# A change to a kernel

A Trainium2 kernel in raw Bass. Each change is traced through the code before it is run; then its result is given, and at the end why.

## The inputs

From the reference program:

~~~python
D_MODEL = 1024
BATCH = 1
SEQ = 256
DEPTH = 1
D_MIX = D_MODEL
MLA_HEADS = 8
MLA_NOPE = 64
MLA_ROPE = 32
MLA_V = 64
MLA_Q_RANK = 384
MLA_KV_RANK = 256
ROPE_BASE = 10000.0
MOBA_HEADS = 8
MOBA_HEAD_DIM = 64
MOBA_BLOCK = 256
MOBA_TOPK = 3
Q_BLOCK = 128
D_FF = 2816
FFN_RES = 0.5
EPS = 1e-6
NEG_INF = -1e30
IN_SPLITS = (MLA_Q_RANK, MLA_KV_RANK, MLA_ROPE,
             MOBA_HEADS * MOBA_HEAD_DIM, MOBA_HEADS * MOBA_HEAD_DIM, MOBA_HEADS * MOBA_HEAD_DIM)
D_IN = sum(IN_SPLITS)
D_CAT = MLA_HEADS * MLA_V + MOBA_HEADS * MOBA_HEAD_DIM
DEPTH_2 = 2
CHUNK = 64
N_MIXERS = 4
NORM_EPS = 1e-6
PLE_DIM = 256
SSD_D_INNER = 2 * D_MODEL
SSD_HEAD_DIM = 64
SSD_HEADS = SSD_D_INNER // SSD_HEAD_DIM
SSD_GROUPS = 4
SSD_HEADS_PER_GROUP = SSD_HEADS // SSD_GROUPS
SSD_STATE = 128
SSD_CONV = 4
SSD_CONV_DIM = SSD_D_INNER + 2 * SSD_GROUPS * SSD_STATE
SSD_IN_DIM = SSD_D_INNER + SSD_CONV_DIM + SSD_HEADS
RET_HEADS = 4
RET_QK_DIM = D_MODEL // RET_HEADS
DIFF_HEADS = 8
def setup_inputs(seed=0):
    out = dict(first_inputs(seed))
    for name, value in second_inputs(seed + 1).items():
        if name != "x":
            out[name + "_2"] = value
    return out
def setup_inputs(seed=0):
    import zlib
    import numpy as np
    out = dict(_drawn_inputs(seed))
    spreads = {}
    factors = {'ffn1_norm': 4.05,
     'mix_norm': 4.4,
     'mla_q_norm': 8.0,
     'mla_kv_norm': 8.0,
     'ffn2_norm': 5.013,
     'ffn_norm_2': 5.385,
     'ple_norm_2': 5.606,
     'ret_norm_2': 3.23}
    for name, (base, spread) in spreads.items():
        noise = np.random.default_rng([zlib.crc32(name.encode()), seed]).standard_normal(out[name].shape)
        drawn = base * np.exp(spread * noise) if base else spread * noise
        out[name] = __import__('jax').numpy.asarray(drawn.astype(out[name].dtype))
    for name, factor in factors.items():
        out[name] = (out[name] * factor).astype(out[name].dtype)
    return out
~~~

## The kernel

This version passes the check below. Parts that the changes do not touch are left out, as marked.

~~~python
from contextlib import ExitStack
import numpy as np
import concourse.bass as bass
from concourse import mybir
ALU = mybir.AluOpType
ACT = mybir.ActivationFunctionType
AX_X = mybir.AxisListType.X
F32 = mybir.dt.float32
F32R = mybir.dt.float32r
I32 = mybir.dt.int32
U32 = mybir.dt.uint32
P = 128
S = 256
NT = S // P
D = 1024
KD = D // P
# ... lines 17 to 19 left out
BANK = 512
FF = 2816
PAIRS = FF // (2 * P)
UNIT = 2048
RING = 4
HIGHS = 3
# ... lines 26 to 29 left out
LATENT = Q_RANK + KV_RANK + ROPE
# ... lines 31 to 36 left out
SSD_HEADS, SSD_GROUPS, SSD_P = 32, 4, 64
HEADS_OF_GROUP = SSD_HEADS // SSD_GROUPS
SSD_RING = 4
TURN_BANKS = ((0, 1, 6, 7, 2, 3, 4, 5), (4, 5, 6, 7, 0, 1, 2, 3))
# ... lines 41 to 43 left out
GROUP = DI // SSD_GROUPS
# ... lines 45 to 57 left out
PEER_HEADS, KEYS, TOPK = 8, 128, 16
SLOTS = 8
ROWS = NT * PEER_HEADS
DIAGS = 4
EARLY_HEADS = 2
EARLY_ROWS = 8
HEAD_AT = {2: 1, 3: 13, 4: 25, 5: 40, 6: 56, 7: 72}
# ... lines 65 to 70 stand in the diff
C_INV = C_MASKT + TRI
C_IOTA = C_INV + HALF
# ... lines 73 to 78 left out
(N_FFN1, N_MIX, N_FFN2, N_FINAL1, N_SSD, N_PEER0, N_PLE0, N_RET, N_PEER1, N_PLE1, N_FINAL) = range(11)
T_OF = {n: i for i, n in enumerate((N_FFN1, N_MIX, N_FFN2, N_SSD, N_PEER0, N_PLE0, N_RET, N_PEER1, N_PLE1))}
ROW_OF = {n: i for i, n in enumerate((N_FINAL1, N_PEER0, N_PEER1, N_FINAL))}
(E_FFN1, E_MIX, E_FFN2, E_SSD, E_RET) = range(5)
BUSY_BEFORE = {N_FFN1: 3, N_MIX: 3, N_FFN2: 3, N_SSD: 10}
# ... lines 84 to 92 stand in the diff
H_OF = {N_MIX: 1, N_FFN2: 2, N_FINAL1: 3, N_PEER0: 4, N_PLE0: 5, N_RET: 6, N_PEER1: 7, N_PLE1: 8, N_FINAL: 9}
U_FFN = 3 * PAIRS
U_MIX = 3 + 4 + 2 + 2 + 1 + 4
U_SSD = 1 + CONV_PAIRS + 8 + 8
U_PEER = 1 + 8
U_PLE = 4 + 1
U_RET = 8 + 8 + 8 + 8
A_FFN1 = 0
A_MIX = A_FFN1 + U_FFN
# ... lines 102 to 104 left out
A_PLE0 = A_PEER0 + U_PEER
A_RET = A_PLE0 + U_PLE
A_PEER1 = A_RET + U_RET
A_PLE1 = A_PEER1 + U_PEER
UNITS = A_PLE1 + U_PLE
WHOLE = (A_PEER0 + 1, A_PEER1 + 1)
# ... lines 111 to 116 stand in the diff
    c[:, C_ID:C_ID + P] = i == j
    c[:, C_TRI:C_TRI + P] = i <= j
# ... lines 119 to 141 left out
def build(nc, x, pos_row, pos_col, consts_d, ret_consts_d, vecs_d, gains_d, gain_cols_d, wide_d, units_d, conv_d, pt_d, uv0, uv1, out):
    with ExitStack() as ctx:
        def sb(name, shape, dt=F32):
            return ctx.enter_context(nc.sbuf_tensor(name, shape, dt))
        def sem(name):
            return ctx.enter_context(nc.semaphore(name))
# ... lines 148 to 151 left out
        bank = [ctx.enter_context(nc.psum_tensor(f"bank{i}", [P, BANK], F32)) for i in range(8)]
        h = sb("h", [P, NT, D])
        xn = sb("xn", [P, NT, D])
        xT = (sb("xT_hi", [P, KD, S], F32R),
              sb("xT_lo", [P, KD, S], F32R))
        lw, w_lo = twins("lw", [P, RING, UNIT])
        w_hi = sb("w_hi", [P, HIGHS, UNIT], F32R)
# ... lines 159 to 183 left out
        ARENA = 23808
        arena, arena_rounded = twins("arena", [P, ARENA])
# ... lines 186 to 198 left out
        at = [0]
# ... lines 200 to 222 left out
        at = [at_k]
# ... lines 224 to 227 left out
        at = [at_soft]
# ... lines 229 to 241 left out
        at = [0]
# ... lines 243 to 266 left out
        at = [0]
# ... lines 268 to 279 left out
        at = [0]
# ... lines 281 to 283 left out
        score = region(at, "score", ROWS + 1, 2 * KEYS)
# ... lines 285 to 288 left out
        q_rows = diag.rearrange("p (t e) c -> p t (e c)", t=NT)
        keys = wide[:, :].rearrange("p (r k) -> p r k", k=KEYS)
# ... lines 291 to 296 stand in the diff
        top_f = sb("top_f", [P, 2, TOPK])
        sel_s = sb("sel_s", [P, TOPK])
# ... lines 299 to 318 left out
        gain_loaded = [sem(f"gain_loaded{i}") for i in range(2)]
        wide_loaded = sem("wide_loaded")
# ... lines 321 to 328 stand in the diff
        stored = sem("stored")
        dve_order = sem("dve_order")
# ... lines 331 to 338 left out
        tile_dve = sem("tile_dve")
        first_tile = sem("first_tile")
        gate_first = sem("gate_first")
# ... lines 342 to 416 left out
        rv_act = sem("rv_act")
        rv_dve = sem("rv_dve")
# ... lines 419 to 444 left out
        pg_ready = sem("pg_ready")
# ... lines 446 to 450 left out
        def wait_h(eng, n, t):
            if n == N_FFN1:
                eng.wait_ge(x_loaded[t], 16)
            elif n == N_SSD:
                eng.wait_ge(normed, 2 * N_FINAL1 + t + 1)
            else:
                eng.wait_ge(h_ready, 2 * (H_OF[n] - 1) + t + 1)
# ... lines 458 to 460 left out
        def _(sp):
            def load_unit(u, slot, stored=0):
                sp.dma_start(lw[:, slot, :], units_d[u + stored]).then_inc(lw_loaded[slot], 16)
# ... lines 464 to 469 left out
            def load_units(first, end, stored=0):
                turns = (end - first) // RING
                if turns:
                    with sp.Fori(0, turns) as i:
                        for u in range(first, first + RING):
                            sp.wait_ge(lw_used, RING * i + (u - RING + 1))
                            load_unit(RING * i + u, u % RING, stored)
                for u in range(first + turns * RING, end):
                    sp.wait_ge(lw_used, u - RING + 1)
# ... lines 479 to 483 left out
            for layer, first in enumerate((A_PLE0 + 1, A_PLE1 + 1)):
# ... lines 485 to 495 left out
                sp.wait_ge(row_landed[SLOTS - 2], 16 * (layer + 1) * (ROWS * TOPK // SLOTS))
                loaded = first
            load_units(loaded, UNITS)
            for t in range(NT):
                sp.wait_ge(normed, 2 * N_FINAL + t + 1)
# ... lines 501 to 503 left out
        def _(pool):
            def gathers(layer):
                table = (uv0, uv1)[layer]
                done = layer * ROWS * TOPK
                def two_rows(pair):
                    for par in range(2):
                        if pair == 0 and par == 0:
                            pool.wait_ge(expert_early, layer + 1)
                        else:
                            pool.wait_ge(expert_ready, layer * (ROWS + 1) + 2 * pair + par + 1)
                        for k in range(TOPK):
                            if (pair, par, k) == (0, 0, EARLY_ROWS):
                                pool.wait_ge(expert_ready, layer * (ROWS + 1) + 1)
                            slot = k % SLOTS
                            pool.wait_ge(slot_free, done + SLOTS * layer + (2 * pair + par) * TOPK + k + 1)
# ... lines 519 to 523 left out
                for pair in range(ROWS // 2):
# ... lines 525 to 529 left out
            for t in range(NT):
                nc.gpsimd.tensor_tensor(
                    y[:, t, :].rearrange("p (h c) -> p h c", c=SSD_P), xs[:, t, :].rearrange("p (h c) -> p h c", c=SSD_P),
# ... lines 533 to 538 stand in the diff
        def peer_rows(rows):
            for pair in range(ROWS // 2):
                rows(2 * pair, 2 * TOPK * pair)
# ... lines 542 to 549 left out
        def _(act):
# ... lines 551 to 555 left out
            def copy(o, i):
                return nc.scalar.activation(o, i, ACT.Copy)
            units_split = [0]
# ... lines 559 to 572 stand in the diff
                        high_part(u)
                units_split[0] = max(units_split[0], min(last, UNITS))
            def multiplied(n, ahead=AHEAD):
                split(n + ahead)
                act.wait_ge(lw_used, n)
            def load_gain(n):
                act.dma_start(gain[:, ROW_OF[n] % 2, :], gains_d[ROW_OF[n]].partition_broadcast(P)).then_inc(gain_loaded[ROW_OF[n] % 2], 16)
            def square_root_table(i):
                nc.scalar.activation(warm[:, i:i + 1], ident[:, 0:1], ACT.Sqrt)
            def norm(n, ahead=0):
# ... lines 583 to 588 left out
                for t in range(NT):
# ... lines 590 to 592 left out
                    nc.scalar.activation(rt[:, t:t + 1], ss[:, t:t + 1], ACT.Sqrt, bias=eps, scale=1.0 / D).then_inc(root_ready, 1)
# ... lines 594 to 604 left out
            def sigmoid_table(i):
                nc.scalar.activation(warm[:, i:i + 1], ident[:, 0:1], ACT.Sigmoid)
            def root_tile(n, t):
# ... lines 608 to 610 left out
                nc.scalar.activation(rt[:, t:t + 1], ss[:, t:t + 1], ACT.Sqrt, bias=eps, scale=1.0 / D).then_inc(root_ready, 1)
            def high_tile(n, t, ks=range(KD)):
                for k in ks:
                    half, at = k // HALF_KD, k % HALF_KD
                    if at == 0:
                        act.wait_ge(tile_turned, 2 * TILE_NO[n, t] + half + 1)
                    ins = nc.scalar.activation(xT[0][:, k, t * P:(t + 1) * P], bank[TILE_BANKS[n][t][half]][:, at * P:(at + 1) * P],
                                               ACT.Identity, scale=gain_col[:, T_OF[n], k:k + 1])
                    if at == HALF_KD - 1:
                        ins.then_inc(tile_act, 1)
            def ffn(f):
                first = (A_FFN1, A_FFN2)[f]
                def silu(j, i=0):
                    act.wait_ge(lw_used, i * 12 + (first + (3 * j + 1 if j else 2)))
# ... lines 625 to 643 left out
            def attention():
                multiplied(A_MIX + 3)
                copy(u1[:, 0, 0:LATENT // 2], bank[0][:, 0:LATENT // 2])
                copy(u1[:, 0, LATENT // 2:], bank[1][:, 0:LATENT // 2]).then_inc(latent_act, 1)
                def mqk_copy(i):
                    multiplied(A_MIX + 3 + i + 1)
                    copy(mqkT[:, 2 * i:2 * i + 2, :], bank[4 + i][:, :].rearrange("p (k s) -> p k s", s=S)).then_inc(mqk_act, 1)
# ... lines 651 to 726 left out
            def ssd():
# ... lines 728 to 781 left out
                def silu(c):
                    act.wait_ge(z_ready, NT * (c + 1))
                    for t in range(NT):
                        part = z[:, t, c * BANK:(c + 1) * BANK]
# ... lines 786 to 813 left out
            def retention():
# ... lines 815 to 823 left out
                def silu(i):
                    for t in range(NT):
                        nc.scalar.activation(rgate[:, t, i * BANK:(i + 1) * BANK], bank[2 * (i % 2) + t][:, :], ACT.Silu).then_inc(rg_ready, 1)
# ... lines 827 to 837 left out
                act.wait_ge(lw_used, A_RET + 24)
                silu(RET_HEADS - 1)
                group_turn(1)
            def peer(layer):
                first = (A_PEER0, A_PEER1)[layer]
                def queries(i):
# ... lines 844 to 846 left out
                    copy(pqT[:, i % 2], bank[4 + i % 2][:, :].rearrange("p (k s) -> p k s", s=S)).then_inc(pq_act, 1)
                def scores(i):
                    act.wait_ge(score_done, 8 * layer + i + 1)
                    src = bank[6 + i % 2][:, :].rearrange("p (t k) -> p t k", t=NT)
                    for t in ((slice(0, NT),) if i < 7 else (slice(0, 1), slice(1, 2))):
                        dst = score[:, 0:ROWS, :].rearrange("p (t r) k -> p t r k", t=NT)[:, t, i, :]
                        copy(dst, src[:, t, :]).then_inc(score_act, 1)
                def softmax_exp(row):
                    act.wait_ge(sel_ready, row + (layer * (ROWS + 1) + 1))
                    nc.scalar.activation(exps[:, :], sel_s[:, :], ACT.Exp, bias=neg_top[:, 0:1],
                                         accum_out=exp_sum[:, 0:1]).then_inc(exp_ready, 1)
                def first_query(t):
                    if t == 0:
                        act.wait_ge(q_done, layer + 1)
                    else:
                        act.wait_ge(lw_used, first + 2)
                    copy(q_rows[:, t, :], bank[(0, 7)[t]][:, 0:2 * KEYS]).then_inc(q_copied, 1)
# ... lines 864 to 873 left out
                copy(score[:, PEER_HEADS, :], bank[6][:, 2 * KEYS:4 * KEYS]).then_inc(score_act, 1)
# ... lines 875 to 877 left out
                def beside(slot):
# ... lines 879 to 887 left out
                    if slot == PROJ_AT - 8:
                        split((A_PLE0, A_PLE1)[layer] + 1)
                        act.wait_ge(pt_loaded, 16 * (layer + 1))
                        copy(pT[0], pt_whole).then_inc(pT_high, 1)
# ... lines 892 to 895 left out
                def two_rows(row, slot):
                    for par in range(2):
                        for k in range(TOPK):
                            act.wait_ge(dot_done, (layer * ROWS + row + par) * TOPK + k + 1)
                            nc.scalar.activation(act_h[par][:, k:k + 1], hid[par][:, k:k + 1], ACT.Gelu).then_inc(gelu_done, 1)
                            beside(slot + par * TOPK + k)
                            if k == 7:
                                softmax_exp(row + par + 1)
                peer_rows(two_rows)
            def ple(layer):
                n, first = (N_PLE0, N_PLE1)[layer], (A_PLE0, A_PLE1)[layer] + 1
                def sigmoid(c, t):
                    if t == 0:
                        act.wait_ge(gate_first, 2 * layer + c + 1)
# ... lines 910 to 944 stand in the diff
            norm(N_FFN1, A_FFN1 + 1)
            act.dma_start(consts[:, C_FIRST:], consts_d[:, C_FIRST:]).then_inc(others_loaded, 16)
# ... lines 947 to 950 left out
            load_gain(N_FINAL1)
            load_gain(N_PEER0)
# ... lines 953 to 957 left out
            norm(N_FINAL1)
            norm(N_SSD)
# ... lines 960 to 966 stand in the diff
            ple(1)
        @block.vector
        def _(dve):
            n_dve = [0]
            V = nc.vector
            def link(ins):
                n_dve[0] += 1
# ... lines 974 to 991 stand in the diff
                    if u not in WHOLE:
                        low_part(u)
                units_split[0] = max(units_split[0], min(last, UNITS))
            def multiplied(n):
                split(n + AHEAD)
                dve.wait_ge(lw_used, n)
# ... lines 998 to 1000 left out
            def norm(n, ahead=0):
# ... lines 1002 to 1011 left out
                                               ALU.mult, ALU.mult).then_inc(normed, 1)
                if n != N_FFN1:
# ... lines 1014 to 1020 stand in the diff
                            split(ahead)
                        dve.wait_ge(xT_act, 4 * WHOLE_NO[n] + b + 1)
                        for e in range(2):
                            k = 2 * b + e
                            ins = V.scalar_tensor_tensor(xT[1][:, k, :], bank[TURN_BANK + b][:, e * S:(e + 1) * S], gain_col[:, T_OF[n], k:k + 1],
                                                         xT[0][:, k, :].bitcast(F32), ALU.mult, ALU.subtract)
                        ins.then_inc(xT_dve, 1)
            def scale_tile(n, t):
                dve.wait_ge(root_ready, NT * n + t + 1)
                link(V.reciprocal(rs[:, t:t + 1], rt[:, t:t + 1]))
                if n == N_FINAL:
                    if t == 0:
                        wait_gain(dve, n)
                    V.scalar_tensor_tensor(xn[:, t, :], h[:, t, :], rs[:, t:t + 1], gain[:, ROW_OF[n] % 2, :],
                                           ALU.mult, ALU.mult).then_inc(normed, 1)
                else:
                    V.tensor_scalar(xn[:, t, :], h[:, t, :], rs[:, t:t + 1], None, ALU.mult).then_inc(normed, 1)
            def low_tile(n, t, ks=range(KD)):
                for k in ks:
                    half, at = k // HALF_KD, k % HALF_KD
                    if at == 0:
                        dve.wait_ge(tile_act, 2 * TILE_NO[n, t] + half + 1)
                    ins = V.scalar_tensor_tensor(xT[1][:, k, t * P:(t + 1) * P], bank[TILE_BANKS[n][t][half]][:, at * P:(at + 1) * P],
                                                 gain_col[:, T_OF[n], k:k + 1], xT[0][:, k, t * P:(t + 1) * P].bitcast(F32),
                                                 ALU.mult, ALU.subtract)
                    if at == HALF_KD - 1:
                        ins.then_inc(tile_dve, 1)
# ... lines 1048 to 1050 left out
            def add_to_h(sources, scale=None, last=True):
                for i, (b, t, c) in enumerate(sources):
                    part = h[:, t, c:c + BANK]
# ... lines 1054 to 1065 left out
            def ffn(f):
                first = (A_FFN1, A_FFN2)[f]
                def hidden(j, i=0):
# ... lines 1069 to 1078 left out
                    V.tensor_tensor(hT[1][:, j % 2], h_full[:, :, :], hT[0][:, j % 2].bitcast(F32), ALU.subtract).then_inc(hT_ready, 1)
# ... lines 1080 to 1211 left out
            def group_norm(m, g, src, gate):
# ... lines 1213 to 1216 left out
                for t in range(NT):
                    part = src[:, t, g * GROUP:(g + 1) * GROUP]
# ... lines 1219 to 1252 left out
            def ssd():
# ... lines 1254 to 1270 left out
                def cums():
# ... lines 1272 to 1274 left out
                    both, low = slice(0, 2 * SSD_HEADS), slice(SSD_HEADS, 2 * SSD_HEADS)
# ... lines 1276 to 1306 left out
                def carry(g):
                    part = slice(g * GROUP, (g + 1) * GROUP)
# ... lines 1309 to 1314 left out
                def gate_y(g, tiles=range(NT)):
# ... lines 1316 to 1319 left out
                    for t in tiles:
                        part = y[:, t, g * GROUP:(g + 1) * GROUP]
# ... lines 1322 to 1376 left out
            def peer(layer):
# ... lines 1378 to 1382 left out
                def sums(of, n):
                    half = n // EARLY_ROWS
# ... lines 1385 to 1491 left out
                def weigh(row, par):
                    dve.wait_ge(exp_ready, row + (layer * (ROWS + 1) + 1))
                    V.reciprocal(exp_inv[:, :], exp_sum[:, :]).then_inc(top_order, 1)
                    dve.wait_ge(top_order, order(row, 27))
                    V.tensor_scalar(weight[par][:, :], exps[:, :], exp_inv[:, 0:1], None, ALU.mult).then_inc(top_order, 1)
                def picked(row, n):
                    dve.wait_ge(top_order, order(row, n))
                def spread(s, par, k):
                    dve.wait_ge(gelu_done, s + (layer * ROWS * TOPK + 1))
                    dve.wait_ge(slot_free, s + (layer * ROWS * TOPK + SLOTS * (layer + 1) - DIAGS + 1))
                    V.tensor_scalar(diag[:, k % DIAGS, :], ident, act_h[par][:, k:k + 1], weight[par][:, k:k + 1],
                                    ALU.mult, ALU.mult).then_inc(diag_ready, 1)
# ... lines 1504 to 1509 left out
                def beside(slot):
# ... lines 1511 to 1515 left out
                    if slot == PROJ_AT - 5:
                        dve.wait_ge(pT_high, layer + 1)
                        V.tensor_tensor(pT[1], pt_whole, pT[0].bitcast(F32), ALU.subtract).then_inc(pT_low, 1)
# ... lines 1519 to 1526 left out
                def add_tile(tile):
                    dve.wait_ge(slot_free, (layer + 1) * SLOTS + (layer * NT + tile + 1) * PEER_HEADS * TOPK)
                    add_to_h([(2 * tile + c, tile, c * BANK) for c in range(2)])
                def two_rows(first, slots):
                    tile = first // PEER_HEADS
                    for par in range(2):
                        row = first + par
                        ahead = pick(row + 1, 1 - par)
                        n, start = None, SECOND_FROM if row == 0 else 0
                        for k in range(TOPK):
# ... lines 1537 to 1549 stand in the diff
                                n = next(ahead, None) if k >= start else None
                            if k == 10:
                                weigh(row + 1, 1 - par)
# ... lines 1553 to 1558 stand in the diff
                def gated(c, t):
                    part = slice(c * BANK, (c + 1) * BANK)
                    dve.wait_ge(pg_ready, 4 * layer + 2 * c + t + 1)
                    link(V.tensor_tensor(ple_mul[:, t, part], bank[4 + 2 * c + t][:, :], ple_gate[:, t, part], ALU.mult))
# ... lines 1563 to 1588 stand in the diff
            norm(N_MIX)
            attention()
# ... lines 1591 to 1601 left out
        def _(pe):
            unit = [0]
# ... lines 1604 to 1606 left out
            def next_unit(u=None, i=0):
                if u is None:
                    while unit[0] in WHOLE:
# ... lines 1610 to 1621 stand in the diff
                return mm(o, lhsT[1], rhs[0], False, stop, **more)
            def arrived(k):
                if arriving[0] and k % 2 == 0:
                    pe.wait_ge(arriving[0][0], arriving[0][1] + k // 2 + 1)
            def both(parts, *at):
                return [a[at] for a in parts]
            def stay_busy(b, products):
                for _ in range(products):
                    mm(bank[b][:, 0:S], zeros, consts[:, 0:S], True, True)
# ... lines 1631 to 1645 left out
            def turn_tile(n, t):
                pe.wait_ge(normed, NT * n + t + 1)
                for half in range(2):
                    for at in range(HALF_KD):
                        k = half * HALF_KD + at
                        ins = nc.tensor.transpose(bank[TILE_BANKS[n][t][half]][:, at * P:(at + 1) * P], xn[:, t, k * P:(k + 1) * P], ident)
                    ins.then_inc(tile_turned, 1)
            ALL = slice(None)
# ... lines 1654 to 1656 left out
            def turned_steps(outs, src, u=None, i=0, units_left=None):
                w = [a.rearrange("p (k n) -> p k n", k=KD) for a in next_unit(u, i)]
                for e in range(2):
                    if e == 1 and units_left is not None:
                        pe.wait_ge(lw_used, units_left)
                    for k in range(KD):
# ... lines 1663 to 1665 left out
                        if (e, k) == (1, KD - 1):
                            arriving[0] = None
                            ins.then_inc(lw_used, 1)
# ... lines 1669 to 1671 left out
            def rows(*layer):
                for _ in row_steps(*layer):
                    pass
            def row_steps(outs, src, kts, width, by_tile=False):
                K, at_k = sum(kts), 0
                for n in kts:
                    w = [a[:, 0:n * width].rearrange("p (k n) -> p k n", n=width) for a in next_unit()]
                    if by_tile and at_k + n == K:
                        for o, t, a, b in outs:
# ... lines 1681 to 1685 left out
                            ins.then_inc((first_tile, lw_used)[t], 1)
                        yield
                        break
                    for k in range(n):
                        arrived(at_k + k)
                        for o, t, a, b in outs:
                            ins = product(o, both(src, ALL, at_k + k, slice(t * P, (t + 1) * P)), both(w, ALL, k, slice(a, b)),
                                          at_k + k == 0, at_k + k == K - 1)
                        if k == n - 1:
                            ins.then_inc(lw_used, 1)
# ... lines 1696 to 1717 stand in the diff
                    for g in range(2):
                        w = [a.rearrange("p (k n) -> p k n", k=KD) for a in next_unit(u + g, i)]
                        whole, halved = [range(KD)], [range(KD // 2), range(KD // 2, KD)]
                        for part, ft in ((part, ft) for part in (halved if (u, g) == (A_FFN1, 0) and j == 0 else whole) for ft in range(2)):
                            for k in part:
# ... lines 1723 to 1729 stand in the diff
                        ins.then_inc(lw_used, 1)
                def down(u, j, i=0):
                    w = [a.rearrange("p (e n) -> p e n", e=2) for a in next_unit(u, i)]
                    pe.wait_ge(hT_ready, i * 4 + (PAIRS * f + j + 1))
                    for t, ft in ([(t, ft) for ft in range(2) for t in range(NT)] if j < PAIRS - 1 else
                                  [(t, ft) for t in range(NT) for ft in range(2)]):
                        for c in range(2):
                            ins = product(bank[4 + 2 * t + c][:, :], both(hT, ALL, j % 2, ft, slice(t * P, (t + 1) * P)),
# ... lines 1738 to 1740 left out
                    ins.then_inc(lw_used, 1)
# ... lines 1742 to 1749 left out
            def attention():
                half = LATENT // 2
# ... lines 1752 to 1853 left out
            def group_out(m, src, srcT):
# ... lines 1855 to 1878 left out
                outs = [bank[TURN_BANKS[m][2 + t]][:, :] for t in range(NT)]
# ... lines 1880 to 1900 left out
            def ssd():
# ... lines 1902 to 1987 left out
                    if i >= SSD_LAG:
                        outputs(i - SSD_LAG)
# ... lines 1990 to 2005 stand in the diff
                    turned_pair(halves(bank[i % 4]), xT)
                pe.wait_ge(rotated, 8)
                pe.wait_ge(rv_act, 4)
                pe.wait_ge(rv_dve, 4)
# ... lines 2010 to 2037 left out
            def peer(layer):
# ... lines 2039 to 2051 left out
                def first_query(t):
                    for k in range(KD):
                        if k % HALF_KD == 0:
                            pe.wait_ge(tile_dve, 2 * TILE_NO[n, t] + k // HALF_KD + 1)
# ... lines 2056 to 2059 left out
                    else:
                        ins.then_inc(lw_used, 2)
# ... lines 2062 to 2072 left out
                for b in range(4):
                    mm(bank[b][:, :], zeros, consts[:, 0:BANK], True, True).then_inc(slot_free, SLOTS // 4)
# ... lines 2075 to 2079 left out
                def projection():
# ... lines 2081 to 2083 left out
                    for c in range(2):
                        for t in range(NT):
                            for k in range(2):
                                ins = product(bank[4 + 2 * c + t][:, :], both(pT, ALL, k, slice(t * P, (t + 1) * P)),
                                              both(w, ALL, k, slice(c * BANK, (c + 1) * BANK)), k == 0, k == 1)
                                if (c, t, k) == (1, 1, 1):
                                    ins.then_inc(lw_used, 1)
# ... lines 2091 to 2107 left out
                def two_rows(row, slots):
                    tile = row // PEER_HEADS
                    for par in range(2):
                        for k in range(TOPK):
                            pe.wait_ge(diag_ready, (layer * ROWS + row + par) * TOPK + k + 1)
                            for c in range(2):
                                ins = mm(bank[2 * tile + c][:, :], diag[:, k % DIAGS, :], rows_uv[:, k % SLOTS, D + c * BANK:D + (c + 1) * BANK],
                                         False, True, skip_group_check=True)
                            ins.then_inc(slot_free, 1)
# ... lines 2117 to 2126 stand in the diff
            norm(N_MIX)
            attention()
# ... lines 2129 to 2133 left out
            ple(N_PLE0)
# ... lines 2135 to 2137 left out
def blocks(w, first, last, step, kts):
    k_tiles = np.asarray(w).reshape(-1, P, w.shape[-1])
    for a in range(first, last, step):
        k = 0
        for n in kts:
            part = k_tiles[k:k + n, :, a:a + step].transpose(1, 0, 2).reshape(P, -1)
# ... lines 2144 to 2214 left out
~~~

## The check

Each version is built for the chip and then run in the instruction-level simulator with its race detector on. The run must end, and the outputs must be finite and agree with the reference within bounds. A version can fail by a data race, a semaphore race, a deadlock, NaN or inf, wrong values, a read of memory that it has not written, or a refusal by the build. The simulator fills memory that was never written with NaN and refuses most reads of bytes that still belong to an earlier tile. The race detector takes semaphore waits and drains, with what follows from them, as order. Queue order serves between TensorE's matmuls and transposes, except in the row-tile case below; on another engine it does not order a compute instruction's write after an earlier compute instruction's read, whatever the distance. It also counts as data races, when nothing orders them, two engines on one PSUM bank and 32-partition quadrant, reads included; two matmuls from different row tiles of one tiling mode into one bank and quadrant; and two Pool instructions in which different Q7 cores both read or both write the same 16 partitions, the cores being counted from each operand's start partition. A wait on an engine's compute instruction covers its earlier compute instructions. Most reads of SBUF or PSUM bytes last written under another tensor's name are refused, padding included.

## Change 1, to the kernel above

~~~diff
--- before.py
+++ after.py
@@ -65,6 +65,7 @@
 HEAD_SLOTS = KD
 PROJ_AT, PROJ_SLOTS = 92, 8
 SECOND_FROM = 2
+AT_ONCE = 12
 C_ID, C_EPS, C_FIRST = 0, 128, 132
 C_TRI, C_STRI, C_MASK = C_FIRST, C_FIRST + 128, C_FIRST + 256
 C_MASKT = C_MASK + TRI
@@ -84,9 +85,11 @@
 WHOLE_NO = {n: i for i, n in enumerate(BUSY_BEFORE)}
 TURN_BANK = 4
 TILE_NO = {(n, t): NT * i + t for i, n in enumerate((N_PEER0, N_PLE0, N_RET, N_PEER1, N_PLE1)) for t in range(NT)}
-TILE_BANKS = {N_PEER0: ((2, 3), (4, 5)), N_PEER1: ((2, 3), (4, 5)), N_PLE0: ((0, 1), (2, 3)), N_RET: ((4, 6), (5, 7)), N_PLE1: ((0, 1), (2, 3))}
+TILE_BANKS = {N_PEER0: ((2, 3), (4, 5)), N_PEER1: ((2, 3), (4, 5)), N_PLE0: ((0, 1), (1, 3)), N_RET: ((4, 6), (5, 7)), N_PLE1: ((0, 1), (1, 3))}
 HALF_KD = KD // 2
 TURN_FIRST = 9
+GATE_TURN, NEXT_TURN = 12, 9
+RET_TURN = 9
 ADD_AT = PEER_HEADS * TOPK + 3
 SQUARE_AT, SCALE_AT, TURN_AT, HIGH_AT = ADD_AT + 4, ADD_AT + 8, ADD_AT + 11, ADD_AT + 12
 LOW_AT = HIGH_AT + HALF_KD
@@ -111,6 +114,11 @@
 LOADS = {u: sum(v not in WHOLE for v in range(u % RING, u + 1, RING)) for u in range(UNITS)}
 SPLIT_UNITS = [u for u in range(UNITS) if u not in WHOLE]
 SPLIT_NO = {u: i for i, u in enumerate(SPLIT_UNITS)}
+ASIDE = (A_PLE0 + 4, A_PLE1 + 4)
+HIGH_UNITS = [u for u in SPLIT_UNITS if u not in ASIDE]
+HIGH_NO = {u: i for i, u in enumerate(HIGH_UNITS)}
+HALVED = (A_FFN1, *range(A_PLE0 + 1, A_PLE0 + 5), A_RET, *range(A_PLE1 + 1, A_PLE1 + 5))
+HALVED_NO = {u: i for i, u in enumerate(HALVED)}
 def shape_constants():
     c = np.zeros((P, C_END), np.float32)
     i, j = np.arange(P)[:, None], np.arange(P)[None, :]
@@ -291,6 +299,9 @@
         at = [0]
         ple_gate = region(at, "ple_gate", NT, D)
         ple_mul = region(at, "ple_mul", NT, D)
+        hi_aside = arena_rounded[:, (SLOTS - 2) * 2 * D:(SLOTS - 1) * 2 * D]
+        def high_of(u):
+            return hi_aside if u in ASIDE else w_hi[:, HIGH_NO[u] % HIGHS, :]
         pt_whole = vecs[:, 0:2 * S].rearrange("p (k s) -> p k s", s=S)
         top_v = sb("top_v", [P, 2, TOPK])
         top_i = sb("top_i", [P, 2, TOPK], U32)
@@ -321,8 +332,8 @@
         lw_loaded = [sem(f"lw_loaded{i}") for i in range(RING)]
         lw_used = sem("lw_used")
         warm_set = sem("warm_set")
-        first_hi = sem("first_hi")
-        first_lo = sem("first_lo")
+        half_hi = sem("half_hi")
+        half_lo = sem("half_lo")
         hi_ready = sem("hi_ready")
         lo_ready = sem("lo_ready")
         ret_loaded = sem("ret_loaded")
@@ -533,6 +544,7 @@
                     vecs[:, V_SKIP:V_SKIP + SSD_HEADS].unsqueeze(2).to_broadcast([P, SSD_HEADS, SSD_P]),
                     ALU.mult).then_inc(skip_ready, 1)
             gathers(0)
+            pool.wait_ge(lw_used, A_PLE0 + 2)
             nc.gpsimd.dma_start(wide[:, :], wide_d[1].partition_broadcast(P)).then_inc(wide_loaded, 16)
             gathers(1)
             pool.wait_ge(gather_turn, 2 * ROWS * TOPK)
@@ -559,14 +571,14 @@
             def high_part(u, i=0):
                 no = SPLIT_NO[u]
                 act.wait_ge(lw_loaded[u % RING], i * (12 // RING * 16) + 16 * LOADS[u])
-                if no >= HIGHS:
-                    act.wait_ge(lw_used, i * 12 + (SPLIT_UNITS[no - HIGHS] + 1))
-                if u == A_FFN1 and i == 0:
+                if u not in ASIDE and no >= HIGHS:
+                    act.wait_ge(lw_used, i * 12 + (HIGH_UNITS[HIGH_NO[u] - HIGHS] + 1))
+                if u in HALVED and i == 0:
                     half = UNIT // 2
-                    copy(w_hi[:, 0, 0:half], lw[:, 0, 0:half]).then_inc(first_hi, 1)
-                    copy(w_hi[:, 0, half:], lw[:, 0, half:]).then_inc(hi_ready, 1)
+                    copy(high_of(u)[:, 0:half], lw[:, u % RING, 0:half]).then_inc(half_hi, 1)
+                    copy(high_of(u)[:, half:], lw[:, u % RING, half:]).then_inc(hi_ready, 1)
                     return
-                copy(w_hi[:, no % HIGHS, :], lw[:, u % RING, :]).then_inc(hi_ready, 1)
+                copy(high_of(u), lw[:, u % RING, :]).then_inc(hi_ready, 1)
             def split(last):
                 for u in range(units_split[0], min(last, UNITS)):
                     if u not in WHOLE:
@@ -910,35 +922,35 @@
                     else:
                         act.wait_ge(lw_used, first + 2 * (c + 1))
                     nc.scalar.activation(ple_gate[:, t, c * BANK:(c + 1) * BANK], bank[2 * c + t][:, :], ACT.Sigmoid).then_inc(pg_ready, 1)
-                split(first + 1)
+                split(first + 2)
                 square_root_table(n)
+                split(first + 3)
                 root_tile(n, 1)
-                split(first + 2)
+                split(first + 4)
                 high_tile(n, 1)
-                split(first + 3)
-                sigmoid_table(layer)
                 if layer == 0:
                     act.wait_ge(slot_free, ROWS * TOPK + SLOTS)
                     act.dma_start(ret_consts[:, :], ret_consts_d).then_inc(ret_loaded, 16)
+                    load_gain(N_FINAL)
+                sigmoid_table(layer)
                 sigmoid(0, 0)
-                split(first + 4)
-                sigmoid(0, 1)
                 sigmoid(1, 0)
                 following = (N_RET, N_FINAL)[layer]
                 square_root_table(following)
-                split(A_RET + 1 if layer == 0 else UNITS)
                 root_tile(following, 0)
+                if layer == 0:
+                    high_tile(N_RET, 0)
                 sigmoid_table(layer)
+                sigmoid(0, 1)
+                if layer == 0:
+                    split(A_RET + 2)
                 sigmoid(1, 1)
+                square_root_table(following)
                 if layer == 0:
-                    high_tile(N_RET, 0, range(HALF_KD))
-                    split(A_RET + 2)
-                    high_tile(N_RET, 0, range(HALF_KD, KD))
-                    square_root_table(N_RET)
                     root_tile(N_RET, 1)
+                    split(A_RET + 3)
                     high_tile(N_RET, 1)
                 else:
-                    square_root_table(n)
                     root_tile(N_FINAL, 1)
             act.dma_start(consts[:, 0:C_FIRST], consts_d[:, 0:C_FIRST]).then_inc(consts_loaded, 16)
             act.dma_start(gain_col[:, :, :], gain_cols_d).then_inc(gain_col_loaded, 16)
@@ -960,7 +972,6 @@
             load_gain(N_PEER1)
             ssd()
             peer(0)
-            load_gain(N_FINAL)
             ple(0)
             retention()
             peer(1)
@@ -974,18 +985,20 @@
                 ins.then_inc(dve_order, 1)
                 dve.wait_ge(dve_order, n_dve[0])
             units_split = [0]
-            def first_low(half):
-                dve.wait_ge((first_hi, hi_ready)[half], 1)
+            def low_half(u, half):
+                dve.wait_ge((half_hi, hi_ready)[half], (HALVED_NO[u], SPLIT_NO[u])[half] + 1)
                 part = slice(half * (UNIT // 2), (half + 1) * (UNIT // 2))
-                V.tensor_tensor(w_lo[:, 0, part], lw[:, 0, part], w_hi[:, 0, part].bitcast(F32),
-                                ALU.subtract).then_inc((first_lo, lo_ready)[half], 1)
+                V.tensor_tensor(w_lo[:, u % RING, part], lw[:, u % RING, part], high_of(u)[:, part].bitcast(F32),
+                                ALU.subtract).then_inc((half_lo, lo_ready)[half], 1)
             def low_part(u, i=0):
                 no = SPLIT_NO[u]
-                if u == A_FFN1 and i == 0:
-                    first_low(1)
+                if u in HALVED and i == 0:
+                    if u != A_FFN1:
+                        low_half(u, 0)
+                    low_half(u, 1)
                     return
                 dve.wait_ge(hi_ready, i * 12 + (no + 1))
-                V.tensor_tensor(w_lo[:, u % RING, :], lw[:, u % RING, :], w_hi[:, no % HIGHS, :].bitcast(F32),
+                V.tensor_tensor(w_lo[:, u % RING, :], lw[:, u % RING, :], high_of(u).bitcast(F32),
                                 ALU.subtract).then_inc(lo_ready, 1)
             def split(last):
                 for u in range(units_split[0], min(last, UNITS)):
@@ -1014,7 +1027,7 @@
                     split(ahead)
                 if n in T_OF:
                     if n == N_FFN1:
-                        first_low(0)
+                        low_half(A_FFN1, 0)
                         dve.wait_ge(gain_col_loaded, 16)
                     for b in range(4):
                         if n == N_FFN1 and b == 2:
@@ -1537,13 +1550,17 @@
                             slot = k % SLOTS
                             if tile == 0 and k == start:
                                 dve.wait_ge(score_act, 9 * layer + row + 2)
+                            at_once = row == ROWS - 1 and k > AT_ONCE
+                            if at_once:
+                                assert n is None
+                                spread(row * TOPK + k - 1, par, k - 1)
                             dve.wait_ge(row_landed[slot], 16 * (layer * ROWS * 2 + 2 * row + k // SLOTS + 1))
                             if n is not None:
                                 picked(row + 1, n)
                             V.scalar_tensor_tensor(rows_uv[:, slot, 0:D], rows_uv[:, slot, 0:D], 1.0, xn[:, tile, :], ALU.mult, ALU.mult,
                                                    accum_out=hid[par][:, k:k + 1]).then_inc(dot_done, 1)
                             n = next(ahead, None) if k >= start else None
-                            if k >= 1:
+                            if k >= 1 and not at_once:
                                 if n is not None:
                                     picked(row + 1, n)
                                 spread(row * TOPK + k - 1, par, k - 1)
@@ -1553,6 +1570,7 @@
                             beside(slots + par * TOPK + k)
                         spread(row * TOPK + TOPK - 1, par, TOPK - 1)
                 peer_rows(two_rows)
+                split((A_PLE0, A_PLE1)[layer] + 3)
                 add_tile(1)
             def ple(layer):
                 n, first = (N_PLE0, N_PLE1)[layer], (A_PLE0, A_PLE1)[layer] + 1
@@ -1563,26 +1581,24 @@
                     ins = V.tensor_tensor(h[:, t, part], h[:, t, part], ple_mul[:, t, part], ALU.add)
                     if c == 1:
                         ins.then_inc(h_ready, 1)
-                split(first + 1)
+                split(first + 3)
                 scale_tile(n, 1)
-                split(first + 2)
+                split(first + 4)
                 low_tile(n, 1)
-                split(first + 3)
                 gated(0, 0)
-                split(first + 4)
+                gated(1, 0)
+                following = (N_RET, N_FINAL)[layer]
+                scale_tile(following, 0)
+                if layer == 0:
+                    low_tile(N_RET, 0)
                 gated(0, 1)
-                gated(1, 0)
-                split(A_RET + 1 if layer == 0 else UNITS)
-                scale_tile((N_RET, N_FINAL)[layer], 0)
+                if layer == 0:
+                    split(A_RET + 2)
                 gated(1, 1)
+                scale_tile(following, 1)
                 if layer == 0:
-                    low_tile(N_RET, 0, range(HALF_KD))
-                    split(A_RET + 2)
-                    low_tile(N_RET, 0, range(HALF_KD, KD))
-                    scale_tile(N_RET, 1)
+                    split(A_RET + 3)
                     low_tile(N_RET, 1)
-                else:
-                    scale_tile(N_FINAL, 1)
             V.memset(warm[:, :], 1.0).then_inc(warm_set, 1)
             norm(N_FFN1, A_FFN1 + 1)
             ffn(0)
@@ -1610,12 +1626,14 @@
                         unit[0] += 1
                     u = unit[0]
                     unit[0] += 1
-                no = SPLIT_NO[u]
-                if u == A_FFN1 and i == 0:
-                    pe.wait_ge(first_lo, 1)
+                if u in HALVED and i == 0:
+                    pe.wait_ge(half_lo, HALVED_NO[u] + 1)
                 else:
-                    pe.wait_ge(lo_ready, i * 12 + (no + 1))
-                return w_hi[:, no % HIGHS, :], w_lo[:, u % RING, :]
+                    pe.wait_ge(lo_ready, i * 12 + (SPLIT_NO[u] + 1))
+                return high_of(u), w_lo[:, u % RING, :]
+            def second_half(u):
+                if u in HALVED:
+                    pe.wait_ge(lo_ready, SPLIT_NO[u] + 1)
             def product(o, lhsT, rhs, start, stop, **more):
                 mm(o, lhsT[0], rhs[0], start, False, **more)
                 mm(o, lhsT[0], rhs[1], False, False, **more)
@@ -1696,22 +1714,6 @@
                         yield
                     at_k += n
                 arriving[0] = None
-            def rows_by_tile(n, outs, first_done, turn_at=None):
-                w = []
-                for t in range(NT):
-                    for k in range(KD):
-                        half, at = k // HALF_KD, k % HALF_KD
-                        if (t, k) == (0, turn_at):
-                            turn_tile(n, 1)
-                        if at == 0:
-                            pe.wait_ge(tile_dve, 2 * TILE_NO[n, t] + half + 1)
-                            if t == 0:
-                                w.append([a.rearrange("p (k n) -> p k n", n=BANK) for a in next_unit()])
-                        ins = product(outs[t], both(xT, ALL, k, slice(t * P, (t + 1) * P)), both(w[half], ALL, at, ALL), k == 0, k == KD - 1)
-                        if t == 0 and k == KD - 1 and first_done:
-                            ins.then_inc(first_done, 1)
-                        if t == 1 and at == HALF_KD - 1:
-                            ins.then_inc(lw_used, 1)
             def ffn(f):
                 first = (A_FFN1, A_FFN2)[f]
                 def gate_up(u, j, i=0):
@@ -1723,7 +1725,7 @@
                                 if ft == 0:
                                     arrived(k)
                                 if (u, j, g, ft, k) == (A_FFN1, 0, 0, 0, KD // 2):
-                                    pe.wait_ge(lo_ready, 1)
+                                    second_half(u)
                                 ins = product(bank[2 * (j % 2) + ft][:, g * S:(g + 1) * S], both(w, ALL, k, slice(ft * P, (ft + 1) * P)),
                                               both(xT, ALL, k, ALL), k == 0, k == KD - 1)
                         arriving[0] = None
@@ -1990,16 +1992,31 @@
                 assert next(gate_steps, None) is None
                 group_out(0, y, yT)
             def retention():
-                turn_tile(N_RET, 0)
-                for c in range(4):
-                    if c >= 2:
-                        pe.wait_ge(rv_act, c - 1)
-                        pe.wait_ge(rv_dve, c - 1)
-                    out = [bank[4 + 2 * (c % 2) + t][:, :] for t in range(NT)]
-                    if c == 0:
-                        rows_by_tile(N_RET, out, None, turn_at=KD - 2)
-                    else:
-                        rows([(out[t], t, 0, BANK) for t in range(NT)], xT, (4, 4), BANK)
+                w = []
+                for t in range(NT):
+                    for j in range(KD + HALF_KD):
+                        c, k, at = j // KD, j % KD, j % HALF_KD
+                        if (t, j) == (0, RET_TURN):
+                            turn_tile(N_RET, 1)
+                        if c == 0 and at == 0:
+                            pe.wait_ge(tile_dve, 2 * TILE_NO[N_RET, t] + k // HALF_KD + 1)
+                        if t == 0 and at == 0:
+                            w.append([a.rearrange("p (k n) -> p k n", n=BANK) for a in next_unit()])
+                        if t == 0 and at == HALF_KD // 2:
+                            second_half(unit[0] - 1)
+                        ins = product(bank[4 + 2 * c + t][:, :], both(xT, ALL, k, slice(t * P, (t + 1) * P)), both(w[j // HALF_KD], ALL, at, ALL),
+                                      k == 0, k == KD - 1)
+                        if t == 1 and at == HALF_KD - 1:
+                            ins.then_inc(lw_used, 1)
+                w = [a.rearrange("p (k n) -> p k n", n=BANK) for a in next_unit()]
+                for k in range(HALF_KD, KD):
+                    for t in range(NT):
+                        ins = product(bank[6 + t][:, :], both(xT, ALL, k, slice(t * P, (t + 1) * P)), both(w, ALL, k - HALF_KD, ALL), False, k == KD - 1)
+                ins.then_inc(lw_used, 1)
+                for c in range(2, 4):
+                    pe.wait_ge(rv_act, c - 1)
+                    pe.wait_ge(rv_dve, c - 1)
+                    rows([(bank[4 + 2 * (c % 2) + t][:, :], t, 0, BANK) for t in range(NT)], xT, (4, 4), BANK)
                 for i in range(8):
                     if i >= 4:
                         pe.wait_ge(rotated, i - 3)
@@ -2117,10 +2134,28 @@
                             beside(slots + par * TOPK + k)
                 peer_rows(two_rows)
             def ple(n):
-                pe.wait_ge(tile_dve, 2 * TILE_NO[n, 0] + 2)
-                stay_busy(0, 6)
-                for c in range(2):
-                    rows_by_tile(n, [bank[2 * c + t][:, :] for t in range(NT)], gate_first, turn_at=HALF_KD if c == 0 else None)
+                w = []
+                for t in range(NT):
+                    for j in range(2 * KD):
+                        c, k, at = j // KD, j % KD, j % HALF_KD
+                        if (t, j) == (0, GATE_TURN):
+                            turn_tile(n, 1)
+                        if (t, j) == (0, KD):
+                            wait_h(pe, n, 1)
+                        if (t, j) == (1, NEXT_TURN) and n == N_PLE0:
+                            turn_tile(N_RET, 0)
+                        if c == 0 and at == 0:
+                            pe.wait_ge(tile_dve, 2 * TILE_NO[n, t] + k // HALF_KD + 1)
+                        if t == 0 and at == 0:
+                            w.append([a.rearrange("p (k n) -> p k n", n=BANK) for a in next_unit()])
+                        if t == 0 and at == HALF_KD // 2:
+                            second_half(unit[0] - 1)
+                        ins = product(bank[2 * c + t][:, :], both(xT, ALL, k, slice(t * P, (t + 1) * P)), both(w[j // HALF_KD], ALL, at, ALL),
+                                      k == 0, k == KD - 1)
+                        if t == 0 and k == KD - 1:
+                            ins.then_inc(gate_first, 1)
+                        if t == 1 and at == HALF_KD - 1:
+                            ins.then_inc(lw_used, 1)
             pe.wait_ge(consts_loaded, 16)
             norm(N_FFN1)
             ffn(0)
~~~

### Trace

1. Hunks in order.
 - Constants: `AT_ONCE`; `TILE_BANKS` for N_PLE0/N_PLE1 tile 1 goes from (2,3) to (1,3); `GATE_TURN`, `NEXT_TURN`, `RET_TURN`.
 - `ASIDE`, `HIGH_UNITS`, `HALVED` and their number tables; `hi_aside` (arena words 12288 to 14335), `high_of`.
 - Semaphores `first_hi/lo` become `half_hi/lo`.
 - Pool: `wait_ge(lw_used, A_PLE0 + 2)` before the `wide` load.
 - ACT: `high_part` in halves; `ple` reordered (splits, sigmoids, roots); `load_gain(N_FINAL)` moved into `ple`.
 - DVE: `low_half`; early `spread` in the last row; `split` before `add_tile(1)`; `ple` reordered.
 - PE: `next_unit`, `second_half`; `rows_by_tile` removed; `retention` and `ple` rewritten tile by tile.

2. Do the half splits count correctly? For u in HALVED, ACT raises `half_hi` once and `hi_ready` once, so `hi_ready` still rises once per split unit. DVE `low_half(u, 0)` waits `half_hi` for HALVED_NO+1, and `low_half(u, 1)` waits `hi_ready` for SPLIT_NO+1. A_FFN1 has HALVED_NO 0 and SPLIT_NO 0, so both waits are 1 as before. PE waits `half_lo` HALVED_NO+1, then, in `ple` and `retention`, `second_half` waits `lo_ready` SPLIT_NO+1 at `at == 2`. There a half unit is 1024 elements, or two k-tiles of 512, so at 0 and 1 lie in the first half. The counts hold.

3. Do the high-part buffers wait for their last reader? A_PLE0+4 is aside, so A_RET = A_PLE0+5 is three places after A_PLE0+1 in HIGH_UNITS and waits `lw_used` for A_PLE0+2. PE reaches that count at t=1, j=7 at the latest, since units are released at t=1, at=3: j=3 releases A_PLE0+1. ACT's split of A_RET now stands after `sigmoid(0, 1)`, so that wait alone can be met if `sigmoid(0, 1)` is reached.

4. Is `hi_aside` free when ACT writes it? It covers slot 6 of 2·D words, assuming `rows_uv` lies at the arena's start, whose declaration is left out. In `ple`, ACT runs `root_tile(n, 1)` before `split(first + 4)`. DVE's `scale_tile` needs the new h, and `add_tile(1)` waits `slot_free` for every row of the layer. The width is 2048 = UNIT and 14336 < 23808. No fault is established here.

5. PSUM banks of the PE `ple` loop. t=0, c=0 writes bank 0 after `tile_dve` for half 0, and bank 0 is that half's bank. Bank 2 at (0,8) follows `wait_h(pe, n, 1)`, so `add_tile(1)` has read banks 2 and 3. `turn_tile(n, 1)` at j=12 writes banks 1 and 3: bank 1 held tile 0's half 1, whose `tile_dve` was waited for at j=4. For t=1, bank 1 follows half 0's count and bank 3 follows half 1's. `turn_tile(N_RET, 0)` at (1,9) writes banks 4 and 6, which `gated(0, 0)` and `gated(1, 0)` read; its `normed` wait stands after them on DVE.

6. The last row of `peer`. `at_once` holds for row 15, k from 13 to 15, where `spread(k-1)` stands before the `row_landed` wait. It needs `gelu_done` for k-1, which follows dot k-1, already issued. `assert n is None` depends on how many steps `pick` yields; those lines are left out. The single later `spread` is skipped by `not at_once`, so each k is still spread once.

7. Do the `pg_ready` waits follow the new sigmoid order? Each sigmoid ends `ACT.Sigmoid).then_inc(pg_ready, 1)`. The old ACT order was (0,0), (0,1), (1,0), (1,1), giving counts 1, 2, 3, 4. The wait in `gated` is `dve.wait_ge(pg_ready, 4 * layer + 2 * c + t + 1)`, which gives 1, 2, 3, 4 in that order. This line lies between two hunks (old lines 1559 to 1562) and is not altered. The new ACT order is (0,0), (1,0), (0,1), (1,1).

8. Layer 0 by hand.
 - ACT `sigmoid(0, 0)`: `pg_ready` = 1. ACT `sigmoid(1, 0)`: `pg_ready` = 2.
 - DVE `gated(0, 0)` waits for 1 and passes. DVE `gated(1, 0)` waits for 0+2+0+1 = 3.
 - The third increment is `sigmoid(0, 1)`, which on ACT comes after `root_tile(following, 0)` and `high_tile(N_RET, 0)`.

9. Can ACT reach `sigmoid(0, 1)` without `gated(1, 0)`? The first lines of `root_tile` are left out, so printed lines must decide. `high_tile(N_RET, 0)` waits `tile_turned` for `2 * TILE_NO[N_RET, 0] + 1`. PE raises that in `turn_tile(N_RET, 0)` at (1,9), after `pe.wait_ge(normed, NT * n + t + 1)`. That `normed` comes from DVE's `scale_tile(N_RET, 0)`, which stands after `gated(1, 0)` in the DVE stream. The Trainium skill states that the ScalarE and VectorE queues are strict FIFO, so neither engine can pass its waiting instruction.

10. The cycle by the printed lines: DVE at `pg_ready >= 3`, ACT's `sigmoid(0, 1)` behind `tile_turned`, PE at `normed`, back to DVE. Could another increment break it? Every printed `pg_ready` increment is in `sigmoid`, four per layer, matching the base `4 * layer`. An earlier turn of N_RET tile 0 is no way out: the removed `retention` line was the only other printed one. The cycle closes on every schedule.

11. Remaining places. Even without the cycle, `gated(0, 1)` would wait for only 2, which `sigmoid(1, 0)` meets, so it could read `ple_gate` before its write; that point is not reached. `retention` finishes with w units in order: three in the t loops, the fourth after, and its accumulation into banks 6 and 7 continues with start False. The Pool wait for `lw_used` A_PLE0+2 needs PE at t=1, j=7, ahead of its (1,9) stop, so it takes no part in the cycle.

12. Weighing: the stale `pg_ready` count is met first and on every schedule, at layer 0's `ple`; the too-early `gated(0, 1)` read lies behind it. The forecast is a run in which DVE, ACT and PE wait on each other for ever.

Verdict before the run: it deadlocks (chance of passing: 3 in 100).

### Result

The version deadlocked.

~~~text
DeadlockException: Deadlock detected!
simulate(): machine quiescent with 64 timeline(s) still parked — deadlock:
  core 0 I-16872: parked on SemWait { wait: SyncWait { sync_type: semaphore, id: 129, ant_name: Some("normed"), wait_mode: sem_ge_imm, wait_value: Some(15), wait_reg: None }, receive_overhead_ns: 29 }
  core 0 I-16889:
~~~

## Trying a fix

Steps 7 to 10 found this fault. The parked `normed` wait for 15 is `NT * 7 + 0 + 1`, the PE's `turn_tile(N_RET, 0)`. The cut second line adds nothing. The repair numbers `gated` by the new sigmoid order, `2 * t + c`, which also mends step 11's early read.

~~~diff
--- before.py
+++ after.py
@@ -1577,5 +1577,5 @@
                 def gated(c, t):
                     part = slice(c * BANK, (c + 1) * BANK)
-                    dve.wait_ge(pg_ready, 4 * layer + 2 * c + t + 1)
+                    dve.wait_ge(pg_ready, 4 * layer + 2 * t + c + 1)
                     link(V.tensor_tensor(ple_mul[:, t, part], bank[4 + 2 * c + t][:, :], ple_gate[:, t, part], ALU.mult))
                     ins = V.tensor_tensor(h[:, t, part], h[:, t, part], ple_mul[:, t, part], ALU.add)
~~~

In the order (0,0), (1,0), (0,1), (1,1) the waits become 1, 2, 3, 4, and 5 to 8 for layer 1, each matching its own sigmoid. `gated(1, 0)` then precedes `scale_tile(N_RET, 0)`, so `normed` reaches 15. The `gate_first` and `lw_used` waits of `sigmoid` fit the new PE loop. The risk left is a hidden race over `hi_aside` or the arena, whose regions are partly left out; it seems the smaller likelihood. Chance of passing: 82 in 100.

The patched version passed the check.

The pass confirms that renumbering the wait lets every engine finish; the patched version was not run on a chip. It is a cure: each `gated` call now waits for its own sigmoid, with no order added beyond that, and every part of the change is kept. The forecast's worry over `hi_aside` and the arena rested on left-out regions, and the race detector reported nothing there. No hunk was tested alone. The try's words "which also mends step 11's early read" are false: there was no such read to mend. On DVE `gated(1, 0)` stands before `gated(0, 1)`, and its old wait for 3 already covered the increment of `sigmoid(0, 1)`.

## Why change 1 failed

The deciding rule comes from the code: which instruction a counting wait covers depends on the order of the increments. Before the change the sigmoids ran in the order (0,0), (0,1), (1,0), (1,1), and in that order `2 * c + t + 1` counts each call's own sigmoid. The Trainium skill's strict FIFO for ScalarE and VectorE keeps either engine from passing its stalled instruction, so a chip should hang too (not run).

The trace in hindsight. Steps 7 to 10 decided it: the unaltered `pg_ready` formula against the new sigmoid order.

Step 3's bound "t=1, j=7 at the latest" is true but loose: j=3 releases unit A_PLE0+1, which makes `lw_used` A_PLE0+2. Step 11 is false where it turns the bound into "needs PE at t=1, j=7"; the value is j=3, still ahead of the stop at j=9.

Step 4 rested on the unprinted place of `rows_uv`, step 6 on the left-out `pick`. The patched version built and ran with both unaltered, which supports them in the simulator. Step 11 is also false where it says that `gated(0, 1)` could read `ple_gate` before its write, and step 12 where it puts that read behind the deadlock. Its own wait for 2 is too low, but DVE reaches it only after the wait for 3 in `gated(1, 0)`, and the third increment is that of `sigmoid(0, 1)`. The deadlock was the only fault of the old formula here.

To carry over. When a change reorders the instructions that raise a counting semaphore, recompute every wait on it, including unaltered lines between hunks, and check whether the later increment now stands behind work that needs the waiter.
